# A change to a kernel

A Trainium2 kernel in raw Bass. Each change is traced through the code before it is run; then its result is given, and at the end why.

## The inputs

From the reference program:

~~~python
D_MODEL = 1024
BATCH = 1
SEQ = 128
DEPTH = 2
DEC_BATCH = 1
DEC_SEQ = 256
PAST_LEN = 128
GRID_W = 64
N_HEADS = 4
DK = D_MODEL // 8
DV = D_MODEL // 4
DK_TOT = N_HEADS * DK
DV_TOT = N_HEADS * DV
GATE_RANK = 16
GATE_TAU = 16.0
CHUNK = 64
N_GLA = (DEPTH + 1) // 2
N_MLSTM = DEPTH // 2
GLA_IN = 2 * DK_TOT + 2 * DV_TOT + 2 * GATE_RANK
MLSTM_IN = 2 * DK_TOT + 2 * DV_TOT + 4 * N_HEADS
N_GROUPS = 4
EXPERTS_PER_GROUP = 8
N_EXPERTS = N_GROUPS * EXPERTS_PER_GROUP
D_EXPERT = D_MODEL // 4
TOP_K_IN_GROUP = 2
DN_ALPHA = (2.0 * DEPTH) ** 0.25
DN_BETA = (8.0 * DEPTH) ** -0.25
LN_EPS = 1e-5
kernel_name = "hybrid_gla_mlstm_hmoe_diffusion_step"
F32 = jnp.float32
~~~

The reference program's inputs, by name, type and shape:

~~~text
x_prompt: float32 [1, 128, 1024]
x_sample: float32 [1, 256, 1024]
state_gla_S: float32 [1, 1, 2, 4, 128, 256]
state_mlstm_C: float32 [1, 1, 2, 4, 128, 256]
state_mlstm_n: float32 [1, 1, 2, 4, 128]
state_mlstm_m: float32 [1, 1, 2, 4]
c: float32 [1, 1024]
c_ctx: float32 [1024]
gla_w_in: float32 [1, 1024, 3104]
gla_w_gate: float32 [1, 2, 16, 512]
gla_b_gate: float32 [1, 2, 512]
gla_norm_g: float32 [1, 1024]
gla_w_out: float32 [1, 1024, 1024]
mlstm_w_in: float32 [1, 1024, 3088]
mlstm_b_gates: float32 [1, 4, 4]
mlstm_norm_g: float32 [1, 1024]
mlstm_w_out: float32 [1, 1024, 1024]
adaln_w: float32 [2, 1024, 6144]
adaln_b: float32 [2, 6144]
ln_g: float32 [2, 2, 1024]
ln_b: float32 [2, 2, 1024]
moe_w_group: float32 [2, 1024, 4]
moe_b_group: float32 [2, 4]
moe_w_expert: float32 [2, 1024, 32]
moe_b_expert: float32 [2, 32]
moe_w_gate: float32 [2, 32, 1024, 256]
moe_w_up: float32 [2, 32, 1024, 256]
moe_w_down: float32 [2, 32, 256, 1024]
~~~

## The kernel

This version passes the check below. Parts that the changes do not touch are left out, as marked.

~~~python
from contextlib import ExitStack
import numpy as np
import concourse.bass as bass
from concourse import mybir
F32 = mybir.dt.float32
BF16 = mybir.dt.bfloat16
I32 = mybir.dt.int32
ALU = mybir.AluOpType
ACT = mybir.ActivationFunctionType
AX = mybir.AxisListType.X
P = 128
D = 1024
KD = D // P
DEPTH = 2
# ... lines 15 to 18 left out
H = 4
# ... lines 20 to 26 left out
NE = NGRP * EPG
# ... lines 28 to 34 left out
MAXJ = (NS - 1) // CAP
# ... lines 36 to 50 stand in the diff
OUT_BANK = {2: 6, 3: 7, 4: 2}
# ... lines 52 to 68 left out
def is_neg(v):
    return isinstance(v, int) and v < 0
def backbone_step(nc, A, O):
    ctx = ExitStack()
    with ctx:
        def sb(name, shape, dt=F32):
            return ctx.enter_context(nc.sbuf_tensor(name, shape, dt))
        def sem(name):
            return ctx.enter_context(nc.semaphore(name))
        bank = [ctx.enter_context(nc.psum_tensor(f"bank{i}", [P, 512], F32)) for i in range(8)]
# ... lines 79 to 93 stand in the diff
        cb = sb("cb", [P, KD, 2])
        lng = sb("lng", [P, 2 * DEPTH, KD])
# ... lines 96 to 102 left out
        ident = sb("ident", [P, P])
        ones_d = sb("ones_d", [P, P])
        ones_v = sb("ones_v", [P, P])
        ones = sb("ones", [P, P])
# ... lines 107 to 160 left out
        rows = [part("mix", 2, N) for _ in range(7)]
# ... lines 162 to 170 left out
        cols = sb("cols", [P, 12, H])
# ... lines 172 to 176 left out
        cw = part("moe", SC, N)
        ysl = region[:, 0:SC * D].rearrange("p (a b) -> p a b", a=SC)
# ... lines 179 to 186 stand in the diff
        R = {n: sb("r_" + n, [P, NT]) for n in ("gmax", "gpm", "gsum", "gw", "m1", "m2", "pm", "dd", "den", "w1", "w2", "s1", "s2")}
# ... lines 188 to 200 left out
        xrow = [hT[0:1, 2 + i, 0:MAXJ * NE].rearrange("p (a b) -> p a b", a=MAXJ) for i in range(4)]
        xone = hT[0:1, 6, 0:MAXJ * NE]
# ... lines 203 to 209 stand in the diff
            "fin_state", "yscaled", "z_ready", "lmean", "lcent", "lsq", "lvar", "lstd",
            "rt_ready", "rt_done", "gexp_in", "gexp", "assign", "ranks", "slots", "lists", "pw_ready", "xg_ready",
            "cw_ready", "gu_ready", "sg_ready", "hid_ready", "dn_ready", "ya_done", "yd_done", "ysl_ready",
            "rows_ready", "rows_sb", "exp_in", "exp_out", "colps", "colsb", "y_out", "m_out", "fin_m",
# ... lines 214 to 220 stand in the diff
                 (hng[:, :, :], A["hng"]), (posr[:, :, :], A["posr"]), (posc[:, :, :], A["posc"]),
                 (wglr[:, :, :], A["wglr"]), (bgate[:, :], A["bgate"]), (wrt[:, :, :, :], A["wrt"]), (brt[:, :, :], A["brt"]),
                 (n0[:, :], A["n0"]), (m0[:, :], A["m0"]), (bgt[:, :], A["bgt"])]
        N_SMALL = 16 * len(SMALL)
        N_CONST = 18
# ... lines 226 to 230 left out
        @block.sync
# ... lines 232 to 265 stand in the diff
                def expert_pair(i):
# ... lines 267 to 278 stand in the diff
                sp.wait_ge(S["lists"], l + 1)
                n_ext = sp.value_load(xlisti[0:1, 2 * MAXJ:2 * MAXJ + 1], min_val=0, max_val=MAXJ)
                with sp.If(n_ext > 0):
                    for j in range(3):
                        sp.wait_ge(used[j], N_GROUPS[l])
                    with sp.Fori(0, n_ext) as i:
# ... lines 285 to 289 left out
                        sp.wait_ge(X[l]["dn"], i + 1)
                        sp.sem_inc(S["ring_back"], 1)
            for k in range(0, KD, 2):
                sp.wait_ge(S["y_ready"], k + 2)
                sp.dma_start(O["y"][:, k:k + 2], xT[:, k:k + 2, :]).then_inc(S["y_out"], 16)
            sp.wait_ge(S["y_out"], 16 * KD // 2)
        @block.gpsimd
        def _(pool):
            steps = [0]
            def own(ins):
                steps[0] += 1
                ins.then_inc(S["pool_step"], 1)
                pool.wait_ge(S["pool_step"], steps[0])
            ready = lambda ins: ins.then_inc(S["consts"], 1)
# ... lines 304 to 310 left out
            pool.dma_start(wgate[0:RANK, 0, :], A["wgate"][0]).then_inc(S["wgate_in"], 16)
            pool.dma_start(wgate[RANK:2 * RANK, 1, :], A["wgate"][1]).then_inc(S["wgate_in"], 16)
# ... lines 313 to 342 left out
            for e in range(NE):
# ... lines 344 to 355 stand in the diff
                    for d in range(2):
# ... lines 357 to 366 stand in the diff
                        pool.dma_start(wgt[:, :, 32 * y:32 * y + H], A["wgt"][y]).then_inc(S["wgt_in"], 16)
# ... lines 368 to 371 left out
            for b in range(2):
                pool.wait_ge(out_state[b], 16 * DEPTH * H)
        @block.tensor
        def _(pe):
# ... lines 376 to 382 left out
            read_pieces = []
            def mm(out, lhsT, rhs, start, stop):
                ins = pe.matmul(out, lhsT, rhs, start=start, stop=stop, skip_group_check=True)
                if read_pieces and start and not stop:
# ... lines 387 to 434 stand in the diff
                    return
# ... lines 436 to 444 stand in the diff
                        t = n - 2
# ... lines 446 to 470 left out
            def attend_gla(h):
# ... lines 472 to 483 left out
                for d in range(2):
                    if 2 * h + d >= 1:
                        pe.wait_ge(S["am_ready"], 2 * h + d)
                    for t in range(NT):
# ... lines 488 to 499 stand in the diff
                        for d in range(2):
                            mm(bank[2 + m][:, c], vt[:, b, t, m * P:(m + 1) * P], am[:, d, c], t == 0 and d == 0, False)
                pe.wait_ge(S["kt_sb"], 2 * h + 2)
                pe.wait_ge(S["state_in"], 16)
                made = {}
                steps = chain_steps((0, 1))
                for x, (lat, d, s, n, more) in enumerate(steps):
# ... lines 507 to 515 left out
                    if s > 0 or lat:
                        src = st0[:, d * H + h, :] if s == 0 else st[:, 2 * lat + d, s % 2, :]
# ... lines 518 to 530 left out
            def attend_mlstm(h):
# ... lines 532 to 545 left out
                for d in range(2):
                    for r in (wrow, einr, mir):
                        o = pj()
                        mm(o[:, 0:N], rowsel[:, h, :], r[0:H, d, :], True, True).then_inc(S["pj_ready"], 1)
# ... lines 550 to 555 left out
                pe.wait_ge(S["state_in"], 32)
                for d in range(2):
                    e = 2 * h + d
                    pe.wait_ge(S["am_ready"], 2 * H + e + 1)
                    if d == 1:
                        project_half(1, h + 1, 7)
# ... lines 562 to 567 stand in the diff
                            mm(bank[2 + m][:, c], vt[:, b, t, m * P:(m + 1) * P], am[:, d, c], t == 0, False)
# ... lines 569 to 575 left out
                    for x, (lat, d, s, n, more) in enumerate(steps):
# ... lines 577 to 581 left out
                        if s > 0 or lat:
                            src = st0[:, d * H + h, :] if s == 0 else st[:, 2 * lat + d, s % 2, :]
# ... lines 584 to 599 left out
                            ins.then_inc(S["num_ready"], 1)
# ... lines 601 to 607 stand in the diff
# ... lines 608 to 625 left out
            def out_projection(l, begun):
                pe.wait_ge(S["o_ready"], (l + 1) * H)
                for c in range(KD):
                    j, at = OUT_CHUNKS[c % len(OUT_CHUNKS)]
# ... lines 630 to 679 left out
            def gate_up(l, u, off, out, sig, turn=None):
                for j in range(2):
                    if turn is not None:
                        pe.wait_ge(landed[u][j], turn)
# ... lines 684 to 688 left out
                    if j == 0 and sig is None:
                        ins.then_inc(used[0], 1)
                return ins
            def down(u, hb, b0, b1):
                w = ring[:, u, 2, :].rearrange("p (k n) -> p k n", k=FE)
                for k in range(KD):
                    o = (b0 if k < 4 else b1)[:, (k % 4) * CAP:(k % 4 + 1) * CAP]
                    for f in range(FE):
# ... lines 697 to 703 stand in the diff
# ... lines 704 to 709 left out
                def down_step(e, u, turn):
                    pe.wait_ge(landed[u][2], turn * 16 + 16 * (g0 // G + 1))
                    pe.wait_ge(S["hid_ready"], e + (e0 + 1))
                    pe.sem_inc(used[1], 1)
# ... lines 714 to 723 left out
# ... lines 724 to 737 stand in the diff
# ... lines 738 to 747 left out
            def combine(l):
# ... lines 749 to 774 stand in the diff
                        pe.wait_ge(S["h_ready"], k + 1)
# ... lines 776 to 779 left out
                    for d in range(2):
                        for h in range(H):
                            b = pj()
# ... lines 783 to 788 stand in the diff
                        pe.wait_ge(S["h_ready"], 2 * l * KD + k + 1)
                        ins = mm(b[:, 0:N], wgt[:, k, :], hT[:, k, :], k == 0, k == KD - 1)
# ... lines 791 to 796 stand in the diff
# ... lines 797 to 804 left out
# ... lines 805 to 810 stand in the diff
# ... lines 811 to 818 left out
# ... lines 819 to 825 stand in the diff
            n_pj = [0]
            def own(ins):
                steps[0] += 1
                ins.then_inc(S["act_step"], 1)
                act.wait_ge(S["act_step"], steps[0])
# ... lines 831 to 920 left out
            def normalise(x):
                for k in range(KD):
                    act.wait_ge(S["lcent"], x * KD + k + 1)
                    f(hT[:, k, :], zT[:, k, :], ACT.Square).then_inc(S["lsq"], 1)
                act.wait_ge(S["lvar"], x + 1)
                f(rs, bank[5][:, 0:N], ACT.Sqrt, bias=epst[:, 0:1]).then_inc(S["lstd"], 1)
                for k in range(KD):
                    act.wait_ge(S["z_norm"], x * KD + k + 1)
                    if x < len(AFTER):
                        for c, a, z in STREAMS:
                            ins = f(hT[:, k, a:z], zT[:, k, a:z], ACT.Identity, scale=cg[:, k, c:c + 1], bias=cb[:, k, c:c + 1])
                        ins.then_inc(S["h_ready"], 1)
                    else:
# ... lines 934 to 940 stand in the diff
# ... lines 941 to 944 left out
# ... lines 945 to 955 stand in the diff
                    free(f(num[0:2 * RANK, 0, :], pj()[0:2 * RANK, 0:N], ACT.Copy))
                    act.wait_ge(S["pj_free"], n_pj[0])
                    act.sem_inc(S["gates_in"], 1)
# ... lines 959 to 961 left out
                    act.sem_inc(S["logit_sb"], 1)
# ... lines 963 to 1018 left out
                act.sem_inc(S["cw_ready"], 1)
# ... lines 1020 to 1043 left out
                with act.If(n_ext > 0):
                    act.wait_ge(S["ya_done"], e0 + NE)
                    with act.Fori(0, n_ext) as i:
                        off = act.value_load(xlisti[0:1, bass.ds(i + MAXJ, 1)], min_val=0, max_val=NS)
                        act.wait_ge(X[l]["gu"], i + 1)
                        f(sg[:, 0, :, :], bank[2][:, 0:FE * CAP], ACT.Silu).then_inc(X[l]["sg"], 1)
                        act.wait_ge(X[l]["dn"], i + 1)
                        f(yg[:, 0:4, bass.ds(off, CAP)], bank[4][:, 0:4 * CAP].rearrange("p (k n) -> p k n", k=4),
                          ACT.Copy).then_inc(X[l]["ya"], 1)
# ... lines 1053 to 1057 left out
                act.sem_inc(S["ysl_ready"], 1)
# ... lines 1059 to 1061 left out
        def _(dve):
            steps = [0]
            def own(ins):
                steps[0] += 1
                ins.then_inc(S["dve_step"], 1)
                dve.wait_ge(S["dve_step"], steps[0])
            def behind(ins):
                steps[0] += 1
# ... lines 1070 to 1102 stand in the diff
                    behind(dve.tensor_tensor(cg[:, :, :], scale, lng[:, x, :].unsqueeze(2).broadcast_to([P, KD, 2]), ALU.mult))
                    own(dve.tensor_tensor(cb[:, :, :], scale, lnb[:, x, :].unsqueeze(2).broadcast_to([P, KD, 2]), ALU.mult))
                    own(dve.tensor_tensor(cb[:, :, :], cb[:, :, :], shift, ALU.add))
                for k in range(KD):
# ... lines 1107 to 1116 stand in the diff
                    dve.tensor_tensor(zT[:, k, :], zT[:, k, :], rs, ALU.mult).then_inc(S["z_norm"], 1)
                if x < len(AFTER):
                    dve.wait_ge(S["z_norm"], (x + 1) * KD)
                    for k in range(KD):
                        behind(dve.tensor_scalar(xT[:, k, :], zT[:, k, :], lng[:, x, k:k + 1], lnb[:, x, k:k + 1], ALU.mult, ALU.add))
                    catch_up()
# ... lines 1123 to 1167 left out
            def head_scale(l, h):
# ... lines 1169 to 1175 left out
                catch_up()
# ... lines 1177 to 1200 stand in the diff
            q = KD // 2
            for k in range(q):
                v = xT[:, k, N_CTX:N].rearrange("p (r c) -> p r c", c=GRID_W)
                behind(dve.tensor_tensor(v, v, posr[:, k, :].unsqueeze(2).broadcast_to([P, N_LAT // GRID_W, GRID_W]), ALU.add))
# ... lines 1205 to 1218 stand in the diff
                    for d in range(2):
# ... lines 1220 to 1224 left out
                    for d in range(2):
                        v = [e[:, d * H:(d + 1) * H, :].rearrange("p a (n c) -> p (a n) c", c=CH) for e in (ea, eb, ed)]
                        ref, last = (CH // 2, CH - 1) if d == 0 else (CH - 1 - CH // 2, 0)
                        for dst, at in ((v[0], ref), (v[1], last)):
# ... lines 1229 to 1234 stand in the diff
                    dve.sem_inc(S["exp_in"], 1)
# ... lines 1236 to 1261 left out
                    dve.sem_inc(S["exp_in"], 1)
# ... lines 1263 to 1271 left out
                        ins.then_inc(S["scaled"], 1)
# ... lines 1273 to 1278 stand in the diff
                        v = ed[:, d * H:(d + 1) * H, :].rearrange("p a (n c) -> p a n c", c=CH)
# ... lines 1280 to 1282 left out
                for h in range(H):
                    b = h % 2
                    if l == 0:
# ... lines 1286 to 1293 left out
                        def between(s):
                            if s == 0 and h >= 1:
                                head_scale(0, h - 1)
                            if s == 1 and h + 1 < H:
                                scale_gla(h + 1, (0,))
                        states(l, h, (0, 1), n_ds, between)
# ... lines 1300 to 1305 stand in the diff
                            base = PJ_END[1][h] + 3 * d
# ... lines 1307 to 1314 left out
                            dve.tensor_tensor(qe[:, d, :], qT[:, b, :], einb[:, d, :], ALU.mult).then_inc(S["am_ready"], 1)
                        if h >= 1:
                            head_norm(l, h - 1)
                        for d in range(2):
                            e = 2 * h + d
                            def between(s):
                                if s == 0 and d == 0 and h >= 1:
                                    head_scale(1, h - 1)
# ... lines 1323 to 1329 left out
                            dve.sem_inc(S["den_free"], 1)
# ... lines 1331 to 1334 left out
                            if d == 1:
                                own(dve.tensor_tensor(num[:, :, :], num[:, :, :], nsq[:, :, :], ALU.add))
                                dve.sem_inc(S["num_sb"], 1)
                        dve.sem_inc(S["fin_state"], 1)
                head_norm(l, H - 1)
                head_scale(l, H - 1)
                if l == 1:
                    dve.sem_inc(S["fin_m"], 1)
# ... lines 1343 to 1393 left out
                for q in range(2):
# ... lines 1395 to 1404 left out
                    dve.sem_inc(S["slots"], 1)
# ... lines 1406 to 1409 left out
                dve.sem_inc(S["pw_ready"], 1)
# ... lines 1411 to 1428 left out
                dve.sem_inc(S["lists"], 1)
                e0 = l * NE
                def hidden(e, u):
# ... lines 1432 to 1434 left out
                    dve.tensor_tensor(hid[:, u, :, :].rearrange("p a b -> p (a b)"), sg[:, u, :, :].rearrange("p a b -> p (a b)"),
                                      bank[2 + u][:, FE * CAP:2 * FE * CAP], ALU.mult).then_inc(S["hid_ready"], 1)
                def keep_y(e, u):
                    off = dve.value_load(offi[0:1, bass.ds(e, 1)], min_val=0, max_val=NS)
                    dve.wait_ge(S["dn_ready"], e + (e0 + 1))
                    if not (isinstance(e, int) and e0 + e < 1):
# ... lines 1441 to 1463 stand in the diff
                    dve.wait_ge(S["yd_done"], e0 + NE)
                    with dve.Fori(0, n_ext) as i:
                        off = dve.value_load(xlisti[0:1, bass.ds(i + MAXJ, 1)], min_val=0, max_val=NS)
                        dve.wait_ge(X[l]["sg"], i + 1)
                        dve.tensor_tensor(hid[:, 0, :, :].rearrange("p a b -> p (a b)"), sg[:, 0, :, :].rearrange("p a b -> p (a b)"),
                                          bank[2][:, FE * CAP:2 * FE * CAP], ALU.mult).then_inc(X[l]["hid"], 1)
                        dve.wait_ge(X[l]["dn"], i + 1)
                        dve.tensor_copy(yg[:, 4:8, bass.ds(off, CAP)], bank[5][:, 0:4 * CAP].rearrange("p (k n) -> p k n", k=4))\
# ... lines 1472 to 1481 stand in the diff
           adaln_w, adaln_b, ln_g, ln_b,
# ... lines 1483 to 1489 left out
    def rows(a, cols):
        a = np.asarray(a)[:, cols]
        return a.reshape(-1, P, a.shape[1]).transpose(1, 0, 2).reshape(P, -1)
# ... lines 1493 to 1500 stand in the diff
    for w in (gla_w_in, mlstm_w_in):
# ... lines 1502 to 1510 left out
    w_moe = np.stack([
# ... lines 1512 to 1519 left out
    ins = {
# ... lines 1521 to 1535 left out
        "st_gla": np.asarray(state_gla_S[0, 0]).reshape(2 * H, DK, DV).transpose(1, 0, 2),
# ... lines 1537 to 1546 stand in the diff
    backbone_step(nc, A, O)
    got = run_bass_kernel_spmd(nc, [{"in_" + n: a for n, a in ins.items()}], core_ids=[0]).results[0]
# ... lines 1549 to 1551 left out
~~~

## The check

Each version is built for the chip and then run in the instruction-level simulator with its race detector on. The run must end, and the outputs must be finite and agree with the reference within bounds. A version can fail by a data race, a semaphore race, a deadlock, NaN or inf, wrong values, a read of memory that it has not written, or a refusal by the build. The simulator fills memory that was never written with NaN and refuses most reads of bytes that still belong to an earlier tile.

## Change 1, to the kernel above

~~~diff
--- before.py
+++ after.py
@@ -36,15 +36,24 @@
 SC = NS // P
 G = 2
 PIECE = 2048
-MODW = PIECE // KD
+CT = 4
+MODN = PIECE // CT
+MROUNDS = 6 * D // PIECE
 BIG = 3.0e38
 STREAMS = ((0, 0, N_CTX), (1, N_CTX, N))
-G_MOD, G_HEAD, G_OUT, G_EXP = (8, 0), H, 2, NE
-LAYER_AT = (0, G_MOD[0] + G_HEAD + G_OUT + G_EXP)
-N_GROUPS = (LAYER_AT[1], LAYER_AT[1] + G_HEAD + G_OUT + G_EXP)
-HEAD_AT = (G_MOD[0], LAYER_AT[1])
-M2 = 3
-N_M2 = M2 * NE // 2
+G_MOD, G_HEAD, G_OUT, G_EXP = MROUNDS * KD // 3, H, 2, NE
+ORDER = []
+for _l in range(DEPTH):
+    if _l == 0:
+        ORDER += [("mod", 0, i) for i in range(4)] + [("in", 0, 0)]
+        ORDER += [("mod", 0, i) for i in range(4, G_MOD)] + [("in", 0, h) for h in range(1, H)]
+    else:
+        ORDER += [("mod", 1, i) for i in range(G_MOD)] + [("in", 1, h) for h in range(H)]
+    ORDER += [("out", _l, q) for q in range(G_OUT)] + [("exp", _l, e) for e in range(NE)]
+GROUP = {what: n for n, what in enumerate(ORDER)}
+EXP_AT = [GROUP["exp", l, 0] for l in range(DEPTH)]
+N_GROUPS = [EXP_AT[l] + NE for l in range(DEPTH)]
+MOD_BANK = {(0, 0): 2, (0, 1): 3, (0, 2): 4, (1, 0): 2, (1, 1): 3, (1, 2): 6}
 AFTER = ((0, 3), (1, 0), (1, 3))
 OUT_W = (256, 128, 128)
 OUT_CHUNKS = [(j, c) for j in range(3) for c in range(OUT_W[j] // P)]
@@ -79,15 +88,13 @@
         ring = sb("ring", [P, G, 3, PIECE])
         xT = sb("xT", [P, KD, N])
         hT = sb("hT", [P, KD, N])
-        modrow = hT[0:2, 0:4, :].rearrange("p a b -> p (a b)")[:, 0:G * 2 * MODW].rearrange("p (a b) -> p a b", a=G)
-        m0acc = hT[:, 4:8, :].rearrange("p a b -> p (a b)")[:, 0:G * 2 * MODW].rearrange("p (a b c) -> p a b c", a=G, b=2)
-        mod_banks = (bank[2], bank[5])
+        modrow = sb("modrow", [P, MODN])
         zT = sb("zT", [P, KD, N])
         st0 = sb("st0", [P, 2 * H, DV])
         n0 = sb("n0", [P, 2 * H])
         m0 = sb("m0", [H, 2])
         cT = sb("cT", [P, KD, 2])
-        scT = sb("scT", [P, KD, 2])
+        scT = sb("scT", [P, KD, P // CT])
         mod = sb("mod", [P, DEPTH, 6 * KD, 2])
         modb = sb("modb", [P, DEPTH, 6 * KD])
         cg = sb("cg", [P, KD, 2])
@@ -179,8 +186,6 @@
         sel = region[:, KD * NSP:KD * NSP + NT * NS].rearrange("p (a b) -> p a b", a=NT)
         pw = zT[:, 0:6, :].rearrange("p a b -> p (a b)").rearrange("p (a b) -> p a b", a=NT)
         htw = hT[:, 0:2, :].rearrange("p a b -> p (a b)")
-        m2w = zT[:, :, :].rearrange("p a b -> p (a b)").rearrange("p (m k n) -> p m k n", m=M2, k=KD)
-        m2acc = hT[:, 0:2, :].rearrange("p a b -> p (a b)").rearrange("p (m s n) -> p m s n", m=M2, s=2)
         sg = part("moe", 2, FE, CAP)
         hid = part("moe", 2, FE, CAP)
         lgt = part("moe", NT, NGRP + NE)
@@ -203,7 +208,7 @@
         xlist = sb("xlist", [1, 2 * MAXJ + 1])
         xlisti = sb("xlisti", [1, 2 * MAXJ + 1], I32)
         S = {n: sem(n) for n in (
-            "small_in", "c_in", "x_in", "state_in", "consts", "silu_c", "m0_acc", "m0_step", "m0_used", "mod_sb", "m2_acc", "m2_step", "m2_used", "z_norm", "y_ready", "mod_ready", "h_ready",
+            "small_in", "c_in", "x_in", "state_in", "consts", "sc_zero", "silu_c", "mod_sb", "mod_cols", "z_norm", "y_ready", "mod_ready", "h_ready",
             "pj_ready", "pj_free", "gates_in", "logit_sb", "gate_sp", "gate_d", "e_ready",
             "scaled", "kt_ready", "kt_sb", "sc_ready", "am_ready", "num_ready", "num_sb", "ds_ready",
             "state_ready", "mean_ready", "cent", "sq_ready", "var_ready", "std_ready", "o_ready", "den_free", "num_cp",
@@ -214,7 +219,6 @@
             "dve_step", "act_step", "pool_step", "heads_done", "wgt_in", "wgate_in", "ring_back")}
         out_state = [sem(f"out_state{b}") for b in range(2)]
         used = [sem(f"used{j}") for j in range(3)]
-        m2_landed = [sem(f"m2_landed{m}") for m in range(M2)]
         landed = [[sem(f"landed{u}_{j}") for j in range(3)] for u in range(G)]
         X = [{n: sem(f"x{n}{l}") for n in ("land", "gu", "sg", "hid", "dn", "ya", "yd")} for l in range(DEPTH)]
         SMALL = [(modb[:, :, :], A["modb"]), (lng[:, :, :], A["lng"]), (lnb[:, :, :], A["lnb"]),
@@ -232,34 +236,29 @@
         def _(sp):
             sp.dma_start(cT[:, :, :], A["cT"]).then_inc(S["c_in"], 16)
             def load(g, src, widths=(PIECE,) * 3):
-                u = g[1]
                 for j in range(3):
-                    if not is_neg(g[0] - G):
-                        sp.wait_ge(used[j], g[0] - G + 1)
-                    sp.dma_start(ring[:, u, j, 0:widths[j]], src(j)).then_inc(landed[u][j], 16)
-            def mod_group(i, u):
-                for j, done in enumerate((used[0], used[0], S["m0_acc"])):
-                    if not isinstance(i, int):
-                        sp.wait_ge(done, i * G + (u + 1 - G))
-                    sp.dma_start(ring[:, u, j, :], A["w_mod"][bass.ds((G * i + u) * 3 + j, 1)].rearrange("a p n -> p (a n)"))\
-                        .then_inc(landed[u][j], 16)
-            for u in range(G):
-                mod_group(0, u)
-            sp.dma_start(xT[:, :, :], A["xT"]).then_inc(S["x_in"], 16)
-            with sp.Fori(1, G_MOD[0] // G) as i:
-                for u in range(G):
-                    mod_group(i, u)
-            sp.dma_start(st0[:, :, :], A["st_gla"]).then_inc(S["state_in"], 16)
-            for l in range(DEPTH):
-                g0 = HEAD_AT[l]
-                for h in range(H):
-                    load((g0 + h, h % G), lambda j: A["w_in"][(l * H + h) * 3 + j])
-                g0 += G_HEAD
-                for q in range(G_OUT):
+                    if g >= G:
+                        sp.wait_ge(used[j], g - G + 1)
+                    sp.dma_start(ring[:, g % G, j, 0:widths[j]], src(j)).then_inc(landed[g % G][j], 16)
+            for g, (what, l, n) in enumerate(ORDER):
+                if what == "mod":
+                    load(g, lambda j: A["w_mod"][(l * G_MOD + n) * 3 + j])
+                    if l == 0 and n == 2:
+                        sp.dma_start(xT[:, :, :], A["xT"]).then_inc(S["x_in"], 16)
+                    if l == 0 and n == G_MOD - 1:
+                        sp.dma_start(st0[:, :, :], A["st_gla"]).then_inc(S["state_in"], 16)
+                    continue
+                if what == "in":
+                    load(g, lambda j: A["w_in"][(l * H + n) * 3 + j])
+                    continue
+                if what == "out":
                     at = (0, OUT_W[0] * KD, (OUT_W[0] + OUT_W[1]) * KD)
-                    load((g0 + q, q % G), lambda j: A["w_out"][l * G_OUT + q, :, at[j]:at[j] + OUT_W[j] * KD],
+                    load(g, lambda j: A["w_out"][l * G_OUT + n, :, at[j]:at[j] + OUT_W[j] * KD],
                          [w * KD for w in OUT_W])
-                g0 += G_OUT
+                    continue
+                if n > 0:
+                    continue
+                g0 = g
                 if l == 0:
                     sp.wait_ge(S["heads_done"], 1)
                     sp.dma_start(st0[:, :, :], A["st_ml"]).then_inc(S["state_in"], 16)
@@ -267,12 +266,13 @@
                     for u in range(G):
                         src = lambda j: A["w_moe"][bass.ds((l * NE + G * i + u) * 3 + j, 1)].rearrange("a p n -> p (a n)")
                         if isinstance(i, int):
-                            load((g0 + G * i + u, u), src)
+                            load(g0 + G * i + u, src)
                             continue
                         e = G * i + (l * NE + u - G)
                         for j, (s, n) in enumerate(((used[0], G * i + (g0 + u - G)), (S["gu_ready"], e), (S["dn_ready"], e))):
                             sp.wait_ge(s, n + 1)
                             sp.dma_start(ring[:, u, j, :], src(j)).then_inc(landed[u][j], 16)
+                assert g0 % G == 0
                 expert_pair(0)
                 with sp.Fori(1, NE // G) as i:
                     expert_pair(i)
@@ -344,12 +344,6 @@
                 ins = pool.memset(eidx[:, :, e:e + 1], float(e))
             ready(ins)
             ready(pool.memset(am[:, :, :], 0.0))
-            def mod_chunks(i):
-                for m in range(M2):
-                    if not isinstance(i, int):
-                        pool.wait_ge(S["m2_acc"], i * M2 + (m + 1 - M2))
-                    pool.dma_start(m2w[:, m].rearrange("p k n -> p (k n)"),
-                                 A["w_mod1"][bass.ds(i * M2 + m, 1)].rearrange("a p n -> p (a n)")).then_inc(m2_landed[m], 16)
             for l in range(DEPTH):
                 for h in range(H):
                     pool.wait_ge(S["fin_state"], l * H + h + 1)
@@ -357,10 +351,6 @@
                         dst = (O["new_S"] if l == 0 else O["new_C"])[d, h]
                         pool.dma_start(dst, sfin[:, h % 2, d, :]).then_inc(out_state[h % 2], 16)
                 if l == 0:
-                    pool.wait_ge(S["cw_ready"], 1)
-                    mod_chunks(0)
-                    with pool.Fori(1, NE // G) as i:
-                        mod_chunks(i)
                     pool.wait_ge(S["z_ready"], 2 * KD)
                     own(pool.memset(wgt, 0.0))
                     for y in range(4):
@@ -387,48 +377,23 @@
                     ins.then_inc(used[read_pieces.pop()], 1)
                 return ins
             n_ds = [0]
-            def piece(l, g, j):
-                gg = LAYER_AT[l] + g
+            def piece(gg, j):
                 pe.wait_ge(landed[gg % G][j], 16 * (gg // G + 1))
                 return ring[:, gg % G, j, :]
-            def modulation():
-                def rows(i, u):
-                    for j in range(2):
-                        pe.wait_ge(landed[u][j], (i + 1) * 16)
-                    for k in range(KD):
-                        ins = mm(mod_banks[u][0:2, :].rearrange("p (a b) -> p a b", a=2), scT[:, k, :],
-                                 ring[:, u, 0:2, k * MODW:(k + 1) * MODW], k == 0, k == KD - 1)
-                    ins.then_inc(used[0], 1)
-                def columns(i, u):
-                    pe.wait_ge(S["mod_sb"], i * G + (u + 1))
-                    for c in range(2 * MODW // P):
-                        mm(bank[7][:, bass.ds((i * G + u) * 12 + c * 2, 2)], modrow[:, u, c * P:(c + 1) * P],
-                           ident[0:2, 0:2], True, True)
-                    pe.wait_ge(S["m0_acc"], i * G + (u + 1))
-                    for c in range(MODW // P):
-                        for x in range(2):
-                            ins = mm(bank[7][:, bass.ds((i * G + u) * 12 + (4 * MODW // P + 2 * c + x), 1)],
-                                     m0acc[:, u, x, c * P:(c + 1) * P], ones[:, 0:1], True, True)
-                    ins.then_inc(S["m0_used"], 1)
-                    pe.sem_inc(used[1], 1)
-                    pe.sem_inc(used[2], 1)
-                assert not read_pieces
-                rows(0, 0)
-                pe.wait_ge(S["consts"], N_CONST)
-                with pe.Fori(0, G_MOD[0] // G - 1) as i:
-                    rows(i, 1)
-                    columns(i, 0)
-                    rows(i + 1, 0)
-                    columns(i, 1)
-                rows(G_MOD[0] // G - 1, 1)
-                columns(G_MOD[0] // G - 1, 0)
-                columns(G_MOD[0] // G - 1, 1)
-            def mod_sums(i):
-                for m in range(M2):
-                    pe.wait_ge(S["m2_acc"], i * M2 + (m + 1))
-                    for x in range(2):
-                        ins = mm(bank[0][:, bass.ds(i * (2 * M2) + (2 * m + x), 1)], m2acc[:, m, x, :], ones[:, 0:1], True, True)
-                    ins.then_inc(S["m2_used"], 1)
+            def mod_piece(l, i):
+                r, k = divmod(i, KD)
+                w = piece(GROUP["mod", l, i // 3], i % 3).rearrange("p (c n) -> p c n", c=CT)
+                b = bank[MOD_BANK[l, r]]
+                for c in range(CT):
+                    ins = pe.matmul(b[c * P // CT:(c + 1) * P // CT, :], scT[:, k, :], w[:, c, :],
+                                    start=k == 0, stop=k == KD - 1, skip_group_check=True)
+                ins.then_inc(used[i % 3], 1)
+            def mod_turn(l, r):
+                pe.wait_ge(S["mod_sb"], l * MROUNDS + r + 1)
+                b = bank[MOD_BANK[l, r]]
+                for c in range(MODN // P):
+                    ins = pe.transpose(b[:, c * P:(c + 1) * P], modrow[:, c * P:(c + 1) * P], ident[:, :])
+                ins.then_inc(S["mod_cols"], 1)
             open_bank = [None]
             def project_half(l, h, i):
                 if h >= H:
@@ -436,9 +401,9 @@
                 n = i // 2
                 j = (0, 0, 1, 1, 1, 2, 2)[n]
                 if i % 2 == 0:
-                    piece(l, G_MOD[l] + h, j)
+                    piece(GROUP["in", l, h], j)
                     open_bank[0] = pj()
-                w = ring[:, h % G, j, :].rearrange("p (k n) -> p k n", k=KD)
+                w = ring[:, GROUP["in", l, h] % G, j, :].rearrange("p (k n) -> p k n", k=KD)
                 b = open_bank[0]
                 for k in range(i % 2 * KD // 2, (i % 2 + 1) * KD // 2):
                     if j == 1:
@@ -488,12 +453,16 @@
                         c = slice(t * P, (t + 1) * P)
                         ins = mm(bank[5][:, c], ec[:, d * H + h, c], ea[:, d * H + h, c], True, True)
                     ins.then_inc(S["sc_ready"], 1)
+                if h == 1:
+                    pe.wait_ge(S["mod_ready"], 3)
                 if h >= 1:
                     head_mean(0, h - 1)
                 project(0, h + 1, 0)
                 if h >= 1:
                     head_var(0, h - 1)
                 pe.wait_ge(S["am_ready"], 2 * h + 2)
+                if h == 0:
+                    pe.wait_ge(S["mod_ready"], 2)
                 for m in range(MV):
                     for t in range(NT):
                         c = slice(t * P, (t + 1) * P)
@@ -562,6 +531,8 @@
                         project_half(1, h + 1, 8)
                     if e >= 1:
                         pe.wait_ge(S["num_cp"], e)
+                    if e == 0:
+                        pe.wait_ge(S["mod_ready"], 6)
                     for m in range(MV):
                         for t in range(NT):
                             c = slice(t * P, (t + 1) * P)
@@ -601,7 +572,7 @@
             out_banks = {}
             def out_products(l, c, heads):
                 q, (j, at) = c // len(OUT_CHUNKS), OUT_CHUNKS[c % len(OUT_CHUNKS)]
-                w = piece(l, G_MOD[l] + G_HEAD + q, j)[:, 0:OUT_W[j] * KD].rearrange("p (k n) -> p k n", k=KD)
+                w = piece(GROUP["out", l, q], j)[:, 0:OUT_W[j] * KD].rearrange("p (k n) -> p k n", k=KD)
                 if 0 in heads:
                     if c in OUT_BANK:
                         n_pj[0] += 1
@@ -697,7 +668,7 @@
                         ins = mm(o, w[:, f, k * P:(k + 1) * P], hid[:, hb, f, :], f == 0, f == FE - 1)
                 return ins
             def experts(l):
-                g0 = HEAD_AT[l] + G_HEAD + G_OUT
+                g0 = EXP_AT[l]
                 e0 = l * NE
                 def slots_of(e):
                     return [pe.value_load(offi[0:1, bass.ds(e + u, 1)], min_val=0, max_val=NS) for u in range(G)]
@@ -724,14 +695,10 @@
                 with pe.Fori(1, NE // G) as i:
                     off = slots_of(i * 2)
                     up_step(i * 2, 0, i, off[0])
-                    if l == 0:
-                        mod_sums(i - 1)
                     down_step(i * 2 - 1, 1, i - 1)
                     up_step(i * 2 + 1, 1, i, off[1])
                     down_step(i * 2, 0, i)
                 down_step(NE - 1, 1, NE // G - 1)
-                if l == 0:
-                    mod_sums(NE // G - 1)
                 pe.wait_ge(S["dn_ready"], (l + 1) * NE)
                 pe.sem_inc(used[read_pieces.pop()], 1)
                 pe.wait_ge(S["lists"], l + 1)
@@ -749,26 +716,41 @@
                 pe.wait_ge(S["ya_done"], (l + 1) * NE)
                 pe.wait_ge(S["yd_done"], (l + 1) * NE)
                 pe.wait_ge(S["cw_ready"], l + 1)
-                if l == 0:
-                    pe.wait_ge(S["mod_ready"], 2)
                 for c in range(SC):
                     for q in range(2):
                         b = pj()
                         for k in range(4):
                             ins = pe.transpose(b[:, k * P:(k + 1) * P], yg[:, 4 * q + k, c * P:(c + 1) * P], ident[:, :])
                         ins.then_inc(S["pj_ready"], 1)
+                        if l == 0 and q == 1:
+                            mod_piece(1, c)
+                if l == 0:
+                    for i in range(SC, KD):
+                        mod_piece(1, i)
                 pe.wait_ge(S["ysl_ready"], l + 1)
                 for k in range(KD):
                     b = pj()
                     for c in range(SC):
                         ins = mm(b[:, 0:N], ysl[:, c, k * P:(k + 1) * P], cw[:, c, :], c == 0, c == SC - 1)
                     ins.then_inc(S["pj_ready"], 1)
+                    if l == 0:
+                        for i in range(2):
+                            mod_piece(1, KD + 2 * k + i)
+                        if k == 0:
+                            mod_turn(1, 0)
+                        if k == 6:
+                            mod_turn(1, 1)
                     if k >= 1:
                         norm_mean(2 * l + 1, k - 1)
             pe.wait_ge(S["silu_c"], 1)
             for l in range(DEPTH):
                 if l == 0:
-                    modulation()
+                    for i in range(9):
+                        mod_piece(0, i)
+                    pe.wait_ge(S["consts"], N_CONST)
+                    mod_turn(0, 0)
+                    for i in range(9, 12):
+                        mod_piece(0, i)
                     pe.wait_ge(S["small_in"], N_SMALL)
                     b = pj()
                     for k in range(KD):
@@ -783,6 +765,7 @@
                             mm(b[:, 0:N], wgate[:, d, h * DK:(h + 1) * DK], num[0:2 * RANK, 0, :], True, True)\
                                 .then_inc(S["pj_ready"], 1)
                 else:
+                    mod_turn(1, 2)
                     pe.wait_ge(S["wgt_in"], 64)
                     b = pj()
                     for k in range(KD):
@@ -791,6 +774,12 @@
                     ins.then_inc(S["pj_ready"], 1)
                 for n in range(PJ_HEAD):
                     project(l, 0, n)
+                    if l == 0 and n < 6:
+                        mod_piece(0, 12 + n)
+                if l == 0:
+                    mod_turn(0, 1)
+                    for i in range(18, 24):
+                        mod_piece(0, i)
                 if l == 1:
                     pe.wait_ge(S["rows_ready"], 1)
                     for y, r in enumerate((urow, ulr)):
@@ -805,6 +794,8 @@
                     pe.wait_ge(S["colsb"], 1)
                 for h in range(H):
                     (attend_gla if l == 0 else attend_mlstm)(h)
+                    if l == 0 and h == 0:
+                        mod_turn(0, 2)
                 begun = finish_heads(l)
                 pe.wait_ge(S["num_ready"], H if l == 0 else 3 * H)
                 pe.sem_inc(S["heads_done"], 1)
@@ -819,7 +810,8 @@
         def _(act):
             act.wait_ge(S["c_in"], 16)
             f = act.activation
-            f(scT[:, :, :], cT[:, :, :], ACT.Silu).then_inc(S["silu_c"], 1)
+            act.wait_ge(S["sc_zero"], 1)
+            f(scT[:, :, 0:2], cT[:, :, :], ACT.Silu).then_inc(S["silu_c"], 1)
             for dst, src in SMALL:
                 act.dma_start(dst, src).then_inc(S["small_in"], 16)
             steps = [0]
@@ -934,7 +926,7 @@
                         f(xT[:, k, :], zT[:, k, :], ACT.Identity, scale=lng[:, x, k:k + 1], bias=lnb[:, x, k:k + 1])\
                             .then_inc(S["y_ready"], 1)
             def scaled_by_gate(l, x, p):
-                act.wait_ge(S["mod_ready"], 2 if x == 1 else l + 1)
+                act.wait_ge(S["mod_ready"], MROUNDS * l + 2 + x % 2)
                 for k in range(KD):
                     b = pj()
                     if x % 2 == 0 and k in OUT_BANK:
@@ -945,11 +937,6 @@
                     act.wait_ge(S["pj_free"], n_pj[0])
                     act.sem_inc(S["yscaled"], 1)
             for l in range(DEPTH):
-                if l == 0:
-                    with act.Fori(0, G_MOD[0] // G) as i:
-                        for u in range(G):
-                            act.wait_ge(used[0], i * G + (u + 1))
-                            f(modrow[:, u, :], mod_banks[u][0:2, :], ACT.Copy).then_inc(S["mod_sb"], 1)
                 if l == 0:
                     act.wait_ge(S["small_in"], N_SMALL)
                     act.wait_ge(S["consts"], N_CONST)
@@ -1070,33 +1057,28 @@
                 return ins.then_inc(S["dve_step"], 1)
             def catch_up():
                 dve.wait_ge(S["dve_step"], steps[0])
-            def modulation_ready(l, cols):
-                own(dve.tensor_tensor(mod[:, l, :, :], cols[:, 0:12 * KD].rearrange("p (a b) -> p a b", b=2),
-                                      modb[:, l, :].unsqueeze(2).broadcast_to([P, 6 * KD, 2]), ALU.add))
-                behind(dve.tensor_scalar(mod[:, l, KD:2 * KD, :], mod[:, l, KD:2 * KD, :], 1.0, None, ALU.add))
-                own(dve.tensor_scalar(mod[:, l, 4 * KD:5 * KD, :], mod[:, l, 4 * KD:5 * KD, :], 1.0, None, ALU.add))
+            def mod_rows(l, r):
+                i = r * KD + KD - 1
+                dve.wait_ge(used[i % 3], GROUP["mod", l, i // 3] + 1)
+                dve.tensor_copy(modrow[:, :], bank[MOD_BANK[l, r]][:, :]).then_inc(S["mod_sb"], 1)
+            def mod_columns(l, r):
+                n = l * MROUNDS + r + 1
+                dve.wait_ge(S["mod_cols"], n)
+                c = slice(r * 2 * KD, (r + 1) * 2 * KD)
+                got = bank[MOD_BANK[l, r]][:, :].rearrange("p (b c x) -> p c b x", b=MODN // P, c=CT)[:, :, :, 0:2]
+                own(dve.tensor_tensor(mod[:, l, c, :].rearrange("p (c b) s -> p c b s", c=CT), got,
+                                      modb[:, l, c].rearrange("p (c b) -> p c b", c=CT).unsqueeze(3).broadcast_to([P, CT, MODN // P, 2]), ALU.add))
+                if r != 1:
+                    a = (1 if r == 0 else 4) * KD
+                    own(dve.tensor_scalar(mod[:, l, a:a + KD, :], mod[:, l, a:a + KD, :], 1.0, None, ALU.add))
                 dve.sem_inc(S["mod_ready"], 1)
-            def mod_chunk(i, m):
-                dve.wait_ge(m2_landed[m], i * 16 + 16)
-                if not isinstance(i, int):
-                    dve.wait_ge(S["m2_used"], i * M2 + (m + 1 - M2))
-                for k in range(KD):
-                    if k >= 1:
-                        dve.wait_ge(S["m2_step"], i * (M2 * (KD - 1)) + (m * (KD - 1) + k))
-                    for x in range(2):
-                        acc, w, c = m2acc[:, m, x, :], m2w[:, m, k, :], scT[:, k, x:x + 1]
-                        if k == 0:
-                            ins = dve.tensor_scalar(acc, w, c, None, ALU.mult)
-                        else:
-                            ins = dve.scalar_tensor_tensor(out=acc, in0=w, scalar=c, in1=acc, op0=ALU.mult, op1=ALU.add)
-                    ins.then_inc(S["m2_step" if k < KD - 1 else "m2_acc"], 1)
             def modulate(l, p):
                 for k in range(KD):
                     for s, a, z in STREAMS:
                         ins = dve.tensor_scalar(hT[:, k, a:z], xT[:, k, a:z], mod[:, l, (p + 1) * KD + k, s:s + 1],
                                                 mod[:, l, p * KD + k, s:s + 1], ALU.mult, ALU.add)
                     ins.then_inc(S["h_ready"], 1)
-            def residual(x):
+            def residual(x, between=None):
                 if x < len(AFTER):
                     l, p = AFTER[x]
                     scale, shift = (mod[:, l, i * KD:(i + 1) * KD, :] for i in (p + 1, p))
@@ -1107,10 +1089,14 @@
                     dve.wait_ge(S["yscaled"], x * KD + k + 1)
                     dve.scalar_tensor_tensor(out=zT[:, k, :], in0=xT[:, k, :], scalar=ALPHA, in1=zT[:, k, :],
                                              op0=ALU.mult, op1=ALU.add).then_inc(S["z_ready"], 1)
-            def normalise(x):
+                    if between is not None:
+                        between(k)
+            def normalise(x, between=None):
                 dve.wait_ge(S["lmean"], x + 1)
                 for k in range(KD):
                     dve.tensor_tensor(zT[:, k, :], zT[:, k, :], bank[4][:, 0:N], ALU.subtract).then_inc(S["lcent"], 1)
+                if between is not None:
+                    between()
                 dve.wait_ge(S["lstd"], x + 1)
                 own(dve.reciprocal(rs, rs))
                 for k in range(KD):
@@ -1177,24 +1163,8 @@
                 for m in range(MV):
                     ins = dve.tensor_tensor(oT[:, 2 * h + m, :], num[:, m, :], rT[:, b, m, :], ALU.mult)
                 ins.then_inc(S["o_ready"], 1)
-            def mod_piece(i, u):
-                dve.wait_ge(landed[u][2], i * 16 + 16)
-                if not isinstance(i, int):
-                    dve.wait_ge(S["m0_used"], i * G + (u + 1 - G))
-                for k in range(KD):
-                    if k >= 1:
-                        dve.wait_ge(S["m0_step"], i * (G * (KD - 1)) + (u * (KD - 1) + k))
-                    for x in range(2):
-                        acc, w, c = m0acc[:, u, x, :], ring[:, u, 2, k * MODW:(k + 1) * MODW], scT[:, k, x:x + 1]
-                        if k == 0:
-                            ins = dve.tensor_scalar(acc, w, c, None, ALU.mult)
-                        else:
-                            ins = dve.scalar_tensor_tensor(out=acc, in0=w, scalar=c, in1=acc, op0=ALU.mult, op1=ALU.add)
-                    ins.then_inc(S["m0_step" if k < KD - 1 else "m0_acc"], 1)
             n_ds = [0]
-            dve.wait_ge(S["silu_c"], 1)
-            for u in range(G):
-                mod_piece(0, u)
+            dve.memset(scT[:, :, :], 0.0).then_inc(S["sc_zero"], 1)
             dve.wait_ge(S["small_in"], N_SMALL)
             dve.wait_ge(S["consts"], N_CONST)
             dve.wait_ge(S["x_in"], 16)
@@ -1205,14 +1175,13 @@
                 v = xT[:, q + k, N_CTX:N].rearrange("p (r c) -> p r c", c=GRID_W)
                 behind(dve.tensor_tensor(v, v, posc[:, k:k + 1, :].broadcast_to([P, N_LAT // GRID_W, GRID_W]), ALU.add))
             catch_up()
-            with dve.Fori(1, G_MOD[0] // G) as i:
-                for u in range(G):
-                    mod_piece(i, u)
             for l in range(DEPTH):
                 if l == 0:
-                    dve.wait_ge(S["m0_used"], G_MOD[0])
-                    modulation_ready(0, bank[7])
+                    mod_rows(0, 0)
+                    mod_columns(0, 0)
                     modulate(0, 0)
+                else:
+                    mod_columns(1, 2)
                 if l == 0:
                     dve.wait_ge(S["gate_sp"], 1)
                     own(dve.scalar_tensor_tensor(out=ea, in0=ea, scalar=0.0, in1=eb, op0=ALU.min, op1=ALU.subtract))
@@ -1229,6 +1198,7 @@
                             ins = behind(dve.tensor_tensor(dst, v[2], v[2][:, :, at:at + 1].broadcast_to([P, H * NCH, CH]), ALU.subtract))
                     catch_up()
                     dve.sem_inc(S["gate_d"], 1)
+                    mod_rows(0, 1)
                 else:
                     dve.wait_ge(S["pj_free"], N_PJ_L0 + 1)
                     own(dve.tensor_tensor(graw[0:H], graw[0:H], bgt[:, :].unsqueeze(2).broadcast_to([H, 4, N]), ALU.add))
@@ -1273,6 +1243,8 @@
                 if l == 0:
                     dve.wait_ge(S["e_ready"], 2)
                     scale_gla(0, (0,))
+                    mod_columns(0, 1)
+                    mod_rows(0, 2)
                     dve.wait_ge(S["e_ready"], 4)
                     for d in range(2):
                         last = CH - 1 if d == 0 else 0
@@ -1300,6 +1272,8 @@
                         dve.sem_inc(S["fin_state"], 1)
                         if h + 1 < H:
                             scale_gla(h + 1, (1,))
+                        if h == 0:
+                            mod_columns(0, 2)
                     else:
                         dve.wait_ge(S["sc_ready"], 2 * H + h + 1)
                         for d in range(2):
@@ -1441,23 +1415,14 @@
                         dve.wait_ge(S["yd_done"], e + e0)
                     dve.tensor_copy(yg[:, 4:8, bass.ds(off, CAP)], bank[5 + 2 * u][:, 0:4 * CAP].rearrange("p (k n) -> p k n", k=4))\
                        .then_inc(S["yd_done"], 1)
-                def chunk(i, m):
-                    if l == 0:
-                        mod_chunk(i, m)
                 hidden(0, 0)
-                chunk(0, 0)
                 hidden(1, 1)
-                chunk(0, 1)
                 keep_y(0, 0)
-                chunk(0, 2)
                 with dve.Fori(1, NE // G) as i:
                     hidden(i * 2, 0)
                     keep_y(i * 2 - 1, 1)
-                    chunk(i, 0)
                     hidden(i * 2 + 1, 1)
-                    chunk(i, 1)
                     keep_y(i * 2, 0)
-                    chunk(i, 2)
                 keep_y(NE - 1, 1)
                 n_ext = dve.value_load(xlisti[0:1, 2 * MAXJ:2 * MAXJ + 1], min_val=0, max_val=MAXJ)
                 with dve.If(n_ext > 0):
@@ -1472,10 +1437,18 @@
                            .then_inc(X[l]["yd"], 1)
                         dve.wait_ge(X[l]["yd"], i + 1)
                 if l == 0:
-                    dve.wait_ge(S["m2_used"], N_M2)
-                    modulation_ready(1, bank[0])
-                residual(2 * l + 1)
-                normalise(2 * l + 1)
+                    mod_rows(1, 0)
+                    mod_columns(1, 0)
+                    def mod_next(k):
+                        if k == 4:
+                            mod_rows(1, 1)
+                        if k == KD - 1:
+                            mod_columns(1, 1)
+                    residual(1, mod_next)
+                    normalise(1, lambda: mod_rows(1, 2))
+                else:
+                    residual(3)
+                    normalise(3)
 def kernel(x_prompt, x_sample, state_gla_S, state_mlstm_C, state_mlstm_n, state_mlstm_m, c, c_ctx,
            gla_w_in, gla_w_gate, gla_b_gate, gla_norm_g, gla_w_out,
            mlstm_w_in, mlstm_b_gates, mlstm_norm_g, mlstm_w_out,
@@ -1493,8 +1466,7 @@
     def tokens(a):
         return np.asarray(a).reshape(-1, KD, P).transpose(2, 1, 0)
     r_ = np.r_
-    w_mod = np.asarray(adaln_w[0]).reshape(KD, P, 3 * G_MOD[0], MODW).transpose(2, 1, 0, 3).reshape(3 * G_MOD[0], P, PIECE)
-    w_mod1 = np.asarray(adaln_w[1]).reshape(KD, P, N_M2, P).transpose(2, 1, 0, 3).reshape(N_M2, P, D)
+    w_mod = np.asarray(adaln_w).reshape(DEPTH, KD, P, MROUNDS, PIECE).transpose(0, 3, 1, 2, 4).reshape(DEPTH * MROUNDS * KD, P, PIECE)
     w_in, w_out = [], []
     qk, vo = H * DK, 2 * H * DK
     ro = vo + H * DV
@@ -1537,10 +1509,10 @@
         "st_ml": np.asarray(state_mlstm_C[0, 0]).reshape(2 * H, DK, DV).transpose(1, 0, 2),
         "n0": np.asarray(state_mlstm_n[0, 0]).reshape(2 * H, DK).T,
         "m0": np.asarray(state_mlstm_m[0, 0]).T,
-        "w_mod": w_mod, "w_mod1": w_mod1, "w_in": np.stack(w_in), "w_out": np.stack(w_out), "w_moe": w_moe.reshape(DEPTH * NE * 3, P, PIECE),
+        "w_mod": w_mod, "w_in": np.stack(w_in), "w_out": np.stack(w_out), "w_moe": w_moe.reshape(DEPTH * NE * 3, P, PIECE),
     }
     outs = {"y": (P, KD, N), "new_S": (2, H, DK, DV), "new_C": (2, H, DK, DV), "new_n": (DK, 2 * H), "new_m": (H, 2)}
-    nc = bacc.Bacc("TRN2", target_bir_lowering=False, num_devices=1)
+    nc = bacc.Bacc("TRN2", target_bir_lowering=False, num_devices=1, dynamic_dma_scratch_size=4096)
     ins = {n: np.ascontiguousarray(a) for n, a in ins.items()}
     A = {n: nc.dram_tensor("in_" + n, a.shape, mybir.dt.from_np(a.dtype), kind="ExternalInput").ap() for n, a in ins.items()}
     O = {n: nc.dram_tensor("out_" + n, s, F32, kind="ExternalOutput").ap() for n, s in outs.items()}
~~~

### Trace

1. The hunks in order.
- Constants: CT=4, MODN=512, MROUNDS=3, G_MOD=8. A flat `ORDER` of ring groups replaces `LAYER_AT`/`HEAD_AT`, and `MOD_BANK` names banks 2, 3, 4 and 2, 3, 6.
- Buffers: `modrow` becomes its own [P, 512] tile and `scT` grows to [P, 8, 32]. `m0acc`, `m2w`, `m2acc` and `m2_landed` go.
- Semaphores: `sc_zero` and `mod_cols` come in; the m0 and m2 ones go.
- sync: `load` takes a flat g with slot g % 2, and walks `ORDER`.
- gpsimd: the `mod_chunks` DMAs are removed.
- tensor: `mod_piece` and `mod_turn` are new, `piece` takes the global group, and there are new `mod_ready` waits. Mod pieces are threaded through the projections and through `combine`.
- scalar: Silu writes `scT[:, :, 0:2]` after `sc_zero`; the modrow copies go.
- vector: `mod_rows`, `mod_columns`, `between` hooks and a memset of `scT`.
- host: one `w_mod`, and DMA scratch 4096.

2. Numbers for `ORDER`. MROUNDS = 6*1024/2048 = 3 and G_MOD = 3*8//3 = 8. Layer 0 is mod 0..3 as groups 0..3, in 0 as group 4, mod 4..7 as groups 5..8, in 1..3 as groups 9..11, out as 12 and 13, exp from 14. EXP_AT[0]=14 is even, so `assert g0 % G == 0` holds. Layer 1 starts at 46: mod 46..53, in 54..57, out 58 and 59, exp from 60, even again.

3. New operands. `mod_piece` writes `b[c * P // CT:(c + 1) * P // CT, :]`: 32 partitions starting at 0, 32, 64, 96, one bank, 512 fp32 columns. The stationary operand is `scT[:, k, :]`, 32 columns. By the Trainium skill's PSUM page, `first_mm` clears only the quadrants written, so the four starts at k=0 do not clear each other. `w` is 2048 viewed as 4 x 512, which matches. Columns 2..31 of `scT` are zeroed by `dve.memset(...).then_inc(S["sc_zero"], 1)`, and Silu waits on that. PE waits for `silu_c`. No unwritten byte is read there.

4. The modrow cycle. `mod_rows(0, 0)`: i=7, so it waits for `used[1]` >= GROUP["mod",0,2]+1 = 3, then copies bank 2 and raises `mod_sb` to 1. `mod_turn(0, 0)` waits for 1, transposes four blocks back into bank 2 and raises `mod_cols`. `mod_columns` waits for that. The next `mod_rows(0, 1)` on the vector engine comes after `mod_columns(0, 0)`, so modrow is not overwritten before the transposes finish. Piece 8 writes bank 3, not bank 2. This cycle is ordered.

5. Does `mod_rows(0, 1)` wait for enough? i=15, j=0, group 6, so `used[0]` >= 7. The total of increments up to piece 15 is groups 0..3 (4), group 5 through piece 12, group 4 through the in piece, and group 6 through piece 15. That gives 7 once all three are past. The total works only if group 5 and group 4 have both been counted, whatever their order. That leaves a question about the loader, which relies on the order.

6. The loader's rule is `sp.wait_ge(used[j], g - G + 1)`. For g = 6 that is `used[j]` >= 5, and the DMA then writes `ring[:, 0, j, :]`. The slot's previous owner is group 4, the weights of head 0 of layer 0. The wait means "groups 0..4 released" only if releases follow `ORDER`.

7. The PE stream by hand. Before the projections, `mod_piece(0, 0..11)` release groups 0..3, so `used[0]`, `used[1]`, `used[2]` are 4 each. Then comes `project(l, 0, n)` followed by `mod_piece(0, 12 + n)` for n < 6.
- n=0: `j = (0, 0, 1, 1, 1, 2, 2)[n]` gives piece 0 of group 4, slot 0. Then `mod_piece(0, 12)`: i//3 = 4, so group GROUP["mod",0,4] = 5, slot 1, j=0. Its last matmul does `ins.then_inc(used[i % 3], 1)`, so `used[0]` becomes 5.
- n=1: projection 1 again reads piece 0 of group 4, slot 0.
- then `mod_piece(0, 13)` takes `used[1]` to 5, although projections 2, 3 and 4, the readers of group 4's piece 1, have not started.
- n=2, then `mod_piece(0, 14)` takes `used[2]` to 5, before projections 5 and 6 read piece 2.

8. Could group 4's own release come earlier? It goes through `read_pieces`: `mm` pops it on a later `start and not stop` matmul. The append and the body of `project` are left out. Piece 0 cannot correctly be released before projection 1 has read it, and piece 1 not before projection 4. `mod_piece` calls `pe.matmul` directly, so it pops nothing itself. The fifth increment of `used[0]` is therefore group 5's, not group 4's.

9. Does another wait hold group 6's load? Sync issues group 5's three loads at `used[j]` >= 4, then reaches group 6, j=0, at `used[0]` >= 5. Piece 12 needs `landed[1][0]` >= 48, which is group 5's own DMA, so that load is already issued. The intervening group 5 waits for j=1 and j=2 are met by groups 0..3. The branch after `load` for n=2 only adds the `xT` DMA, which belongs to an earlier group. Nothing else stands before the write.

10. Follow it. With `used[0]` at 5, sync starts DMA group 6, j=0 into `ring[:, 0, 0, :]` while PE's projection 1 reads the same bytes. Projection 1 comes after piece 12 in the PE queue, and no semaphore runs from it to the DMA. The `landed[0][0]` >= 48 wait of `piece` was passed at projection 0 and does not guard the read against a new write. The write and the read are unordered on every schedule.

11. The same happens for j=1: `used[1]` = 5 comes before the PE has waited for `landed[0][1]` >= 48 for group 4. It comes after the j=0 conflict in program order.

12. Remaining places. In layer 1 all mod groups (46..53) are used in `combine` before in 54, so releases follow `ORDER`. Pieces 18..23 follow all the projections. modrow adds 2048 bytes and `scT` 960, small beside the scratch cut. Banks 3 and 4 against the pj rotation of layer 0 depend on left-out lines. The removed m0 and m2 waits go with their increments.

13. Weighing. The certain fault is ring slot 0 reloaded with group 6 while group 4's weights are still to be read, because group 5's release is counted in group 4's place. The race detector should report this DMA write against the matmul reads first. The same conflict for j=1 is second. The forecast is a data race.

Verdict before the run: it fails with a data race (chance of passing: 6 in 100).

### Result

The version failed with a data race.

~~~text
RaceCondition: Single-core race (core 0)
WRITE(ring) without proper synchronization with prior op READ(ring) which is PE instruction #81, but this WRITE is only synchronized with PE instructions through #80. The current op is SDMA packets on HWDGE queue of SP (qSPDynamicHW) engines 0,1,2,3,4,5,6,7,8,9,10,11,12,13,14,15 (#20 on engine 0).
Prior Instruction I-757 :  PE Matmult wait:S[pj_free]>=9 out=[dt.float32@bank0_set:[[512, 128], [1, 384]]] in=[dt.float32@hT_set:[[3072, 128], [1, 384]], dt.float32@ring_set+128:[[12288, 128], [1, 128]]] start_tensor_calc=True stop_tensor_calc=False tile_size=(128, 128) tile_position=(0, 0) 
Current Instruction I-85 :  SP DMACopy wait:S[used0]>=5 out=[dt.float32@ring_set:[[12288, 128], [1, 2048]]] in=[dt.float32@in_w_mod_set+3932160:[[2048, 128], [1, 2048]]] queue=qSPDynamicHW mode=Copy oob_is_err=True cce_op=AluOpType.bypass single_packet=False ant_dge_precooked=True  update:S[landed0_0]+=16
~~~

## Trying a fix

Steps 7 and 10 found this. `used[0]` = 5 came from `mod_piece(0, 12)`; I-85 loads piece 15 (3932160 / 262144) into slot 0, against PE #81, projection 1 of group 4. Releases must follow `ORDER`; moving pieces 12 to 17 before the projections supplies that.

~~~diff
--- before.py
+++ after.py
@@ -46,6 +46,6 @@
 for _l in range(DEPTH):
     if _l == 0:
-        ORDER += [("mod", 0, i) for i in range(4)] + [("in", 0, 0)]
-        ORDER += [("mod", 0, i) for i in range(4, G_MOD)] + [("in", 0, h) for h in range(1, H)]
+        ORDER += [("mod", 0, i) for i in range(6)] + [("in", 0, 0)]
+        ORDER += [("mod", 0, i) for i in range(6, G_MOD)] + [("in", 0, h) for h in range(1, H)]
     else:
         ORDER += [("mod", 1, i) for i in range(G_MOD)] + [("in", 1, h) for h in range(H)]
@@ -388,4 +388,6 @@
                     ins = pe.matmul(b[c * P // CT:(c + 1) * P // CT, :], scT[:, k, :], w[:, c, :],
                                     start=k == 0, stop=k == KD - 1, skip_group_check=True)
+                    if c == 0 and read_pieces:
+                        ins.then_inc(used[read_pieces.pop()], 1)
                 ins.then_inc(used[i % 3], 1)
             def mod_turn(l, r):
@@ -765,4 +767,6 @@
                             mm(b[:, 0:N], wgate[:, d, h * DK:(h + 1) * DK], num[0:2 * RANK, 0, :], True, True)\
                                 .then_inc(S["pj_ready"], 1)
+                            if d * H + h < 6:
+                                mod_piece(0, 12 + d * H + h)
                 else:
                     mod_turn(1, 2)
@@ -775,6 +779,4 @@
                 for n in range(PJ_HEAD):
                     project(l, 0, n)
-                    if l == 0 and n < 6:
-                        mod_piece(0, 12 + n)
                 if l == 0:
                     mod_turn(0, 1)
~~~

Mod groups 4 and 5 are now released during the eight gate products, before group 6 feeds the projections. Piece 18 carries any pending release of group 6, so `used[2]` can reach 9 for `mod_rows(0, 2)` without waiting for a later `mm`, which likely would have deadlocked. Parity and counts stay: piece 15 asks for `used[0]` >= 6. The open risk is bank use in left-out lines, not yet exercised by a full run. Chance of passing: 70 in 100.

The patched version passed the check.

The run confirms that the order holds in the simulator; the patched version was not run on a chip. It cures the fault and gives up the overlap of pieces 12 to 17 with head 0's projections, placing them between gate products instead. "piece 15 asks for `used[0]` >= 6" is wrong: `mod_rows(0, 1)` asks for that, and its count did not stay, since it was 7 before the patch. The deadlock rested on left-out lines, and the pending-release hunk was not tested alone.

## Why change 1 failed

`load` reuses a slot on a bare count, `sp.wait_ge(used[j], g - G + 1)`. Where no other wait orders the load after the reads, that is safe only if, for each piece index, PE makes the increment that reaches this count after its last read of the slot's old group, as it does when it releases groups in `ORDER`.

In the kernel before the change all layer 0 modulation groups finished before the head groups, so the g-th release belonged to the g-th group. The Trainium skill's overview calls unsynced concurrent access a real hazard, so a chip could compute with overwritten weights; not run.

The trace in hindsight. The forecast was right. Steps 6, 7 and 9 decided it, and their counts hold.

Step 12 is false in "Pieces 18..23 follow all the projections": they follow only the `PJ_HEAD` loop of head 0, and `attend_gla` later calls `project(0, h + 1, 0)`.

Step 8 rested in part on the left-out append to `read_pieces`; the message settles it for piece 0, since PE #81 is not covered by the fifth increment.

Step 11's second conflict, group 6's j=1 load against the readers of group 4's piece 1, was not reported. The patched version lacks it: group 4 is now a modulation group, and piece 13 waits for its load and reads it before the release that lets group 6 load. The doubt about banks 3 and 4 is settled only by the simulator pass.

To carry over. When consumers of a ring are interleaved and the loader waits on one release count per piece, list the releases in consumer order and check that the g-th one belongs to the g-th loaded group, or that another wait holds the reload behind the last read.
